# A change to a kernel

A Trainium2 kernel in Tile for eight cores. Each change is traced through the code before it is run; then its result is given, and at the end why.

## The inputs

From the reference program:

~~~python
D_MODEL = 1024
BATCH = 1
SEQ = 512
DEPTH = 2
N_EVEN = (DEPTH + 1) // 2
N_ODD = DEPTH // 2
EPS = 1e-6
GLA_HEADS = 4
GLA_DK = 64
GLA_DV = 128
GLA_RANK = 16
GLA_TAU = 16.0
GLA_CHUNK = 64
GLA_QK = GLA_HEADS * GLA_DK
GLA_V = GLA_HEADS * GLA_DV
SWA_HEADS = 8
SWA_KV_HEADS = 2
SWA_HEAD_DIM = 64
SWA_GROUP = SWA_HEADS // SWA_KV_HEADS
WINDOW = 128
SWA_BLOCK = 128
SWA_Q = SWA_HEADS * SWA_HEAD_DIM
SWA_KV = SWA_KV_HEADS * SWA_HEAD_DIM
N_BUCKETS = 32
MAX_DISTANCE = 128
IN_SPLITS = (GLA_QK, GLA_QK, GLA_V, GLA_V, GLA_RANK, SWA_Q, SWA_KV, SWA_KV)
IN_COLS = GLA_QK + GLA_QK + GLA_V + GLA_V + GLA_RANK + SWA_Q + SWA_KV + SWA_KV
MIX_OUT = GLA_V + SWA_Q
POOL_WINDOWS = (2, 4, 8, 16)
POOL_GROUP = D_MODEL // 4
D_FF = 4 * D_MODEL
kernel_name = "hybrid_gla_swa_pool_adaln"
_drawn_inputs = setup_float32
def setup_float32(seed: int = 0) -> dict:
    key = jax.random.key(0)
    ks = jax.random.split(key, 17)
    f32 = jnp.float32
    nrm = lambda k, s: jax.random.normal(k, s, f32)
    return {
        "x": nrm(ks[0], (BATCH, SEQ, D_MODEL)),
        "c": nrm(ks[1], (BATCH, D_MODEL)),
        "norm_w": 1.0 + 0.05 * nrm(ks[2], (DEPTH, 2, D_MODEL)),
        "ada_w": nrm(ks[3], (DEPTH, 2, D_MODEL, 3 * D_MODEL)) * (0.5 * D_MODEL ** -0.5),
        "ada_b": 0.01 * nrm(ks[4], (DEPTH, 2, 3 * D_MODEL)),
        "attn_w_in": nrm(ks[5], (N_EVEN, D_MODEL, IN_COLS)) * D_MODEL ** -0.5,
        "gla_w_gate": nrm(ks[6], (N_EVEN, GLA_RANK, GLA_QK)) * GLA_RANK ** -0.5,
        "gla_b_gate": 0.1 * nrm(ks[7], (N_EVEN, GLA_QK)),
        "gla_norm_w": 1.0 + 0.05 * nrm(ks[8], (N_EVEN, GLA_DV)),
        "attn_sinks": 0.5 * nrm(ks[9], (N_EVEN, SWA_HEADS)),
        "attn_w_out": nrm(ks[10], (N_EVEN, MIX_OUT, D_MODEL)) * MIX_OUT ** -0.5,
        "rel_bias": 0.5 * nrm(ks[11], (N_BUCKETS, SWA_HEADS)),
        "pool_w": nrm(ks[12], (N_ODD, 4, POOL_GROUP, POOL_GROUP)) * POOL_GROUP ** -0.5,
        "pool_scale": 1.0 + 0.1 * nrm(ks[13], (N_ODD, D_MODEL)),
        "mlp_w1": nrm(ks[14], (DEPTH, D_MODEL, D_FF)) * D_MODEL ** -0.5,
        "mlp_w2": nrm(ks[15], (DEPTH, D_FF, D_MODEL)) * D_FF ** -0.5,
        "final_norm_w": 1.0 + 0.05 * nrm(ks[16], (D_MODEL,)),
    }
def setup_float32(seed=0):
    import zlib
    import numpy as np
    out = dict(_drawn_inputs(seed))
    spreads = {}
    factors = {'gla_b_gate': 7.136,
     'gla_norm_w': 7.063,
     'attn_sinks': 8.0,
     'rel_bias': 2.931,
     'pool_scale': 3.237}
    for name, (base, spread) in spreads.items():
        noise = np.random.default_rng([zlib.crc32(name.encode()), seed]).standard_normal(out[name].shape)
        drawn = base * np.exp(spread * noise) if base else spread * noise
        out[name] = __import__('jax').numpy.asarray(drawn.astype(out[name].dtype))
    for name, factor in factors.items():
        out[name] = (out[name] * factor).astype(out[name].dtype)
    return out
def setup_inputs():
    return {k: jnp.asarray(v).astype(jnp.bfloat16) for k, v in setup_float32(0).items()}
~~~

## The kernel

This version passes the check below.

~~~python
import numpy as np
import ml_dtypes
import concourse.bass as bass
from concourse import mybir
A = mybir.AluOpType
AF = mybir.ActivationFunctionType
AX = mybir.AxisListType
BF = mybir.dt.bfloat16
F32 = mybir.dt.float32
U16 = mybir.dt.uint16
ALL = [list(range(8))]
EIGHT = ("core_a", "core_b", "hbm")
NH = 2
T = 256
NB = 2
NCH = 4
TS = 32
HALO = 16
W = TS + HALO
EPS = 1e-6
NEG = -1e30
def input_shard_spec():
    return {
        "ada_w": (None, None, None, EIGHT),
        "ada_b": (None, None, EIGHT),
        "attn_sinks": (None, EIGHT),
        "rel_bias": (None, EIGHT),
        "attn_w_out": (None, None, EIGHT),
        "mlp_w1": (None, None, EIGHT),
        "mlp_w2": (None, EIGHT, None),
    }
def _t5_bucket(dist):
    d = np.maximum(dist, 1).astype(np.float64)
    large = 16 + (np.log(d / 16) / np.log(128 / 16) * 16).astype(np.int32)
    large = np.minimum(large, 31)
    return np.where(dist < 16, dist, large).astype(np.int32)
def _tables():
    tab = np.zeros((128, 712), np.float32)
    idn, oh, msk = tab[:, 0:128], tab[0:33, 128:512], tab[:, 512:712]
    idn[:] = np.eye(128)
    msk[:, 192:200] = (np.arange(8)[None, :] == np.arange(128)[:, None] // 16)
    j = np.arange(128)[:, None] % 64
    msk[:, 0:64] = (np.arange(64)[None, :] >= j)
    msk[:, 64:192] = np.eye(128)[::-1]
    m = np.arange(384)
    dist = 255 - m
    ok = (dist >= 0) & (dist < 128)
    bk = _t5_bucket(np.maximum(dist, 0))
    oh[0:32] = (bk[None, :] == np.arange(32)[:, None]) & ok[None, :]
    oh[32] = np.where(ok, 0.0, NEG)
    cnt = np.ones((8 * NH, 8 * TS), np.float32)
    for hf in range(NH):
        for r in range(8):
            t = hf * T + r * TS + np.arange(TS)
            for c in range(8):
                w = 2 << (c // 2)
                cnt[hf * 8 + r, c * TS:(c + 1) * TS] = -1.0 / np.minimum(t + 1, w)
    b = ml_dtypes.bfloat16
    return tab.astype(b), cnt.astype(b)
def kernel(tc, ins, outs):
    nc = tc.nc
    out = outs[0]
    pid = nc.partition_id()
    V, S, G, PE, SP = nc.vector, nc.scalar, nc.gpsimd, nc.tensor, nc.sync
    tab_np, cnt_np = _tables()
    tab_d = nc.inline_tensor(tab_np, name="const_tab")
    cnt_d = nc.inline_tensor(cnt_np, name="cnt_tab")
    ET = mybir.EngineType
    with tc.manual_schedule(engines={ET.PE, ET.Activation, ET.DVE}), \
            tc.sbuf_pool(name="sb", bufs=1) as sb, tc.sbuf_pool(name="wk", bufs=2) as wk, \
            tc.psum_pool(name="pa", bufs=2) as pa, tc.psum_pool(name="ps", bufs=6) as ps:
        def bank(shape, dt=F32, name="bank"):
            return ps.tile(shape, dt, name=name, tag="bank")
        def accb(shape, name):
            return pa.tile(shape, F32, name=name, tag="acc")
        def tl(shape, dt, name, tag=None):
            return sb.tile(shape, dt, name=name, tag=tag or name)
        share = {"L1": "lg", "rs1": "og", "x4": "pr", "fin": "osq", "xq4": "xq", "x3b": "U"}
        def wt(shape, dt, name):
            return wk.tile(shape, dt, name=name, tag=share.get(name, name))
        def after(inst, dep):
            if dep is not None:
                tc.add_manual_dep(inst.ins, dep.ins.name, mybir.DependencyInfo(mybir.DependencyClass.Sync, mybir.DependencyReason.DATA), reason="pace")
            return inst
        def ld(dst, src, dep=None, q=None):
            return after((q or SP).dma_start(out=dst, in_=src), dep)
        def col(ap):
            return ap.rearrange("(p o) -> p o", o=1)
        S.preload_act_table_set("natural_log_exp_and_others")
        c_sb = tl([128, 8], BF, "c_sb")
        ld(c_sb[:], ins["c"][0, :].rearrange("(p k) -> p k", p=128))
        tab = tl([128, 712], BF, "tab")
        ident, oh, msk = tab[:, 0:128], tab[0:33, 128:512], tab[:, 512:712]
        h64 = (pid // 2) * 64
        wg = tl([128, 64], BF, "wg")
        ld(wg[:], ins["gla_w_gate"][0, :, bass.ds(h64, 64)].unsqueeze(0).to_broadcast([8, 16, 64]), q=S)
        vec = tl([44, 128], BF, "vec")
        ld(vec[32:44, :], ins["ada_b"].rearrange("l s (j p) -> (l s j) p", p=128), q=S)
        ld(vec[0:32, :], ins["norm_w"].rearrange("l s (k p) -> (l s k) p", p=128), q=S)
        xs = tl([128, 4, 1024], BF, "xs", "bigA")
        xv = ins["x"][0].rearrange("(n p) d -> p n d", p=128)
        ld(xs[:, 0:2], xv[:, 0:2])
        ada0 = tl([128, 8, 384], BF, "ada0", "ada0")
        ld(ada0[:], ins["ada_w"][0, 0].rearrange("(p k) n -> p k n", p=128))
        ld(tab[:], tab_d[:, :])
        wv = ins["attn_w_in"][0].rearrange("(k p) n -> p k n", p=128)
        h64 = (pid // 2) * 64
        wlr = tl([128, 8, 16], BF, "wlr")
        ld(wlr[:], wv[:, :, 1536:1552])
        Win = tl([128, 8, 9, 64], BF, "Win", "bigD")
        for n in (2, 3):
            ld(xs[:, n], xv[:, n])
        rel = tl([33, 1], BF, "rel")
        V.memset(rel[32:33, :], 1.0)
        ld(rel[0:32, :], ins["rel_bias"][:, :], q=S)
        mask = msk[:, 0:64].bitcast(U16)
        flip = msk[:, 64:192]
        bd = tl([128, 8, 64], BF, "bd")
        G.tensor_tensor(out=bd[:], in0=wg[:].unsqueeze(1).to_broadcast([128, 8, 64]), in1=msk[:, 192:200].unsqueeze(2).to_broadcast([128, 8, 64]), op=A.mult)
        bg = tl([128, 1], BF, "bg")
        V.memset(bg[:], 0.0)
        ld(bg[0:64, :], col(ins["gla_b_gate"][0, bass.ds(h64, 64)]), q=G)
        epst = tl([128, 1], F32, "epst")
        V.memset(epst[:], EPS)
        ones1 = tl([128, 128], BF, "ones1")
        V.memset(ones1[:], 1.0)
        ones_dv = tl([128, 128], BF, "ones_dv")
        V.memset(ones_dv[:], 1.0 / 128)
        ones_d = tl([128, 128], BF, "ones_d")
        V.memset(ones_d[:], 1.0 / 1024)
        reset = tl([64, 512], F32, "reset")
        V.memset(reset[:], 1.0)
        V.memset(reset[:].rearrange("p (n c) -> p n c", c=64)[:, :, 0:1], 0.0)
        zero = tl([128, 128], BF, "zero")
        V.memset(zero[:], 0.0)
        bandA = tl([128, 2, 256], BF, "bandA")
        V.memset(bandA[:, 0, 0:128], NEG)
        def warm(n, early=False):
            wb = bank([128, 512], name="warm")
            for _ in range(n):
                if early:
                    PE.matmul(wb[:], lhsT=ones1[:], rhs=ones1[:].unsqueeze(1).to_broadcast([128, 4, 128]), start=True, stop=True)
                else:
                    PE.matmul(wb[:], lhsT=ident, rhs=tab[:, 0:512], start=True, stop=True)
        def allgather(dst, src, pat, stream):
            with tc.collective(replica_groups=ALL, shared_outs=[dst], sems=1, stream=stream) as cc:
                n = cc.remote_dma_broadcast_einops(dst, src, remote_sem=cc.sems[0], repeat=pat)
                cc.wait_inc(cc.sems[0], n, acquire=[dst])
        ce = tl([128, 8], F32, "ce")
        S.activation(out=ce[:], in_=c_sb[:], func=AF.Exp, scale=-1.0)
        cd = tl([128, 8], F32, "cd")
        V.tensor_scalar(out=cd[:], in0=ce[:], scalar1=1.0, scalar2=None, op0=A.add)
        V.reciprocal(out=cd[:], in_=cd[:])
        sc = tl([128, 8], BF, "sc")
        V.tensor_tensor(out=sc[:], in0=cd[:], in1=c_sb[:], op=A.mult)
        vecT = None
        def load_vecT():
            nonlocal vecT
            vecT_p = bank([128, 44], BF, "vecT_p")
            PE.transpose(vecT_p[:], vec[:], ident[0:44, 0:44])
            vecT = tl([128, 60], F32, "vecT")
            V.tensor_copy(vecT[:, 0:44], vecT_p[:])
        mods = [None] * 4
        Avec = [None] * 4
        ada123 = tl([128, 3, 8, 384], BF, "ada123", "ada123")
        ada = [ada0[:]] + [ada123[:, i] for i in range(3)]
        def gemv(idx, name, now=True):
            n = len(idx)
            p = accb([128, 3 * n], "gemv_p") if False else bank([128, 3 * n], F32, "gemv_p")
            for a, i in enumerate(idx):
                for j in range(3):
                    for k in range(8):
                        PE.matmul(p[:, 3 * a + j:3 * a + j + 1], lhsT=ada[i][:, k, j * 128:(j + 1) * 128],
                                  rhs=sc[:, k:k + 1], start=(k == 0), stop=(k == 7))
            snd = tl([128, 3 * n], F32, "snd" + name)
            rcv = tl([128, 8, 3 * n], F32, "rcv" + name)
            def send():
                dep = V.tensor_tensor(out=snd[:], in0=p[:], in1=vecT[:, 32 + 3 * idx[0]:32 + 3 * idx[0] + 3 * n], op=A.add)
                allgather(rcv[:], snd[:], "R p f -> S p R f", "m")
                return dep
            def finish():
                for a, i in enumerate(idx):
                    m = tl([128, 24], F32, f"mod{i}")
                    V.tensor_copy(m[:].rearrange("p (r j) -> p r j", j=3), rcv[:, :, 3 * a:3 * a + 3])
                    mods[i] = m
                    av = tl([128, 8], F32, f"A{i}")
                    V.scalar_tensor_tensor(out=av[:], in0=m[:, 8:16], scalar=1.0, in1=vecT[:, 8 * i:8 * i + 8], op0=A.add, op1=A.mult)
                    Avec[i] = av
            return (send() if now else send), finish
        ssq = tl([128, 4], F32, "ssq")
        rst0 = tl([128, 4], F32, "rst0")
        bst = tl([128, 2, 2, 6], F32, "bst")
        lst0 = tl([128, 4], F32, "lst0")
        xn = tl([128, 4, 1024], BF, "xn", "bigB")
        xT = [None] * 2
        warm(8, True)
        ext = tl([1, 384], BF, "ext")
        band_ld = lambda: ld(bandA[:, 1, :], bass.AP(ext.tensor, ext[:].offset, [list(ext[:].ap[0]), [1, 128], [1, 256]]), q=G)
        def stats_dve(n2, q):
            b = (1, 2)[n2]
            V.bn_stats(out=bst[:, n2, q, :], in_=xs[:, b, q * 512:(q + 1) * 512])
            if q == 1:
                mv = tl([128, 2], F32, f"mv{n2}")
                V.bn_aggr(out=mv[:], in_=bst[:, n2])
                V.scalar_tensor_tensor(out=ssq[:, b:b + 1], in0=mv[:, 0:1], scalar=mv[:, 0:1], in1=mv[:, 1:2], op0=A.mult, op1=A.add)
        def stats_act(n2):
            a = (0, 3)[n2]
            junk = tl([128, 1024], BF, "junk", "sg")
            S.activation(out=junk[:], in_=xs[:, a, :], func=AF.Square, scale=1.0 / 32, accum_out=ssq[:, a:a + 1])
        def rstd(n2):
            sl = slice(2 * n2, 2 * n2 + 2)
            S.activation(out=lst0[:, sl], in_=ssq[:, sl], func=AF.Ln, bias=epst[:, 0:1])
            S.activation(out=rst0[:, sl], in_=lst0[:, sl], func=AF.Exp, scale=-0.5)
        def norm0(n2, ns=(0, 1)):
            for n in [2 * n2 + i for i in ns]:
                V.tensor_scalar(out=xn[:, n, :], in0=xs[:, n, :], scalar1=rst0[:, n:n + 1], scalar2=None, op0=A.mult)
        def norm(n2, n):
            if xT[n2] is None:
                b0, b1 = [bank([128, 4, 256], BF, "xT_p") for _ in range(2)]
                b2 = bank([128, 1, 256], BF, "xT_p") if n2 == 0 else b1[:, 3:4]
                xT[n2] = [b0[:, k] for k in range(4)] + [b1[:, k] for k in range(3)] + [b2[:, 0]]
            for k in range(8):
                PE.transpose(xT[n2][k][:, (n % 2) * 128:(n % 2) * 128 + 128], xn[:, n, k * 128:(k + 1) * 128], ident)
        def evac(n2, dve, act):
            ts = slice(n2 * T, n2 * T + T)
            for k in dve:
                V.tensor_scalar(out=hT[:, k, ts], in0=xT[n2][k], scalar1=Avec[0][:, k:k + 1], scalar2=mods[0][:, k:k + 1], op0=A.mult, op1=A.add)
            for k in act:
                S.activation(out=hT[:, k, ts], in_=xT[n2][k], func=AF.Identity, scale=Avec[0][:, k:k + 1], bias=mods[0][:, k:k + 1])
        stats_act(0)
        stats_dve(0, 0)
        stats_dve(0, 1)
        rstd(0)
        warm(4, True)
        gemv0, mod0_finish = gemv([0], "a", False)
        load_vecT()
        dep0 = gemv0()
        norm0(0)
        wl_p = bank([128, 128], BF, "wlrT_p")
        PE.transpose(wl_p[:], wlr[:].rearrange("p k r -> p (k r)"), ident)
        ep = bank([1, 384], F32, "ext_p")
        PE.matmul(ep[:], lhsT=rel[:], rhs=oh, start=True, stop=True)
        wlrT = tl([128, 128], BF, "wlrT")
        S.copy(wlrT[:], wl_p[:])
        S.copy(ext[:], ep[:])
        band_ld()
        norm(0, 0)
        wp = bank([128, 8, 64], F32, "wp")
        PE.matmul(wp[:], lhsT=wlrT[:], rhs=bd[:], start=True, stop=True)
        S.copy(Win[:, :, 7, :], wp[:])
        norm(0, 1)
        warm(3)
        oth = pid + 1 - (pid % 2) * 2
        for blk, off in ((8, pid * 64 + 1024), (2, h64 + 256), (3, (pid // 4) * 64 + 2064), (0, h64), (1, pid * 64 + 1552),
                         (4, oth * 64 + 512), (5, pid * 64 + 512), (6, (pid // 4) * 64 + 2192)):
            ld(Win[:, :, blk, :], wv[:, :, bass.ds(off, 64)], dep0)
        gnw = tl([128, 1], BF, "gnw")
        ld(gnw[64:128, :], col(ins["gla_norm_w"][0, bass.ds((pid % 2) * 64, 64)]), q=G)
        sink = tl([128, 1], BF, "sink")
        ld(sink[:], ins["attn_sinks"][0:1, 0:1].to_broadcast([128, 1]), q=G)
        vec2 = tl([16, 128], BF, "vec2")
        ld(vec2[0:8, :], ins["final_norm_w"].rearrange("(k p) -> k p", p=128), q=G)
        ld(vec2[8:16, :], ins["pool_scale"][0].rearrange("(k p) -> k p", p=128), q=G)
        wout = tl([128, 8, 128], BF, "wout")
        wov = ins["attn_w_out"][0]
        def ld_ada(i, dep):
            ld(ada[i], ins["ada_w"][i // 2, i % 2].rearrange("(p k) n -> p k n", p=128), dep)
        w1 = [tl([128, 8, 512], BF, f"w1_{l}") for l in range(2)]
        w2 = [tl([128, 4, 1024], BF, f"w2_{l}") for l in range(2)]
        def ld_w1(l, dep, ks=range(8)):
            k = slice(ks[0], ks[-1] + 1)
            ld(w1[l][:, k, :], ins["mlp_w1"][l].rearrange("(k p) n -> p k n", p=128)[:, k, :], dep)
        def ld_w2(l, dep, ms=range(4)):
            m = slice(ms[0], ms[-1] + 1)
            ld(w2[l][:, m, :], ins["mlp_w2"][l].rearrange("(m p) n -> p m n", p=128)[:, m, :], dep)
        ld_ada(1, dep0)
        ld(wout[64:128, :, :], wov[0:512, :].rearrange("(r p) n -> p r n", p=64), dep0)
        ld(wout[0:64, :, :], wov[512:1024, :].rearrange("(r p) n -> p r n", p=64), dep0)
        ld_w1(0, dep0)
        pw = tl([128, 4, 2, 256], BF, "pw")
        ic = tl([128, NH, 8, TS], BF, "ic")
        xo = tl([128, 4, 128], BF, "xo")
        G.tensor_copy(xo[:], xs[:, :, bass.ds(pid * 128, 128)])
        hT = tl([128, 8, 512], BF, "hT", "bigC")
        mod0_finish()
        stats_dve(1, 0)
        evac(0, (0, 1, 2, 3, 7), (4, 5, 6))
        stats_act(1)
        stats_dve(1, 1)
        bgf = tl([128, 1], F32, "bgf")
        G.tensor_copy(bgf[:], bg[:])
        G.tensor_copy(bandA[:, 0, 128:256], bandA[:, 1, 128:256])
        skT = tl([128, 128 + 512], BF, "skT")
        Vt = tl([128, 4, 192], BF, "Vt")
        Z = tl([64, 8, 128], F32, "Zst", "Z")
        stb = tl([64, 8, 128], BF, "stbt", "stb")
        aT = tl([128, 4, 128], BF, "aT")
        G.memset(aT[:], 0.0)
        XT1 = tl([128, 8, HALO + 512], BF, "XT1")
        G.memset(XT1[:, :, 0:HALO], 0.0)
        Uall = tl([128, NH, 8, T], BF, "Uall", "bigE")
        xres = tl([128, 512], BF, "xres")
        gnf = tl([128, 1], F32, "gnf")
        sinkf = tl([128, 1], F32, "sinkf")
        G.tensor_copy(sinkf[:], sink[:])
        G.tensor_copy(gnf[64:128, :], gnw[64:128, :])
        sps = [accb([128, 2, 256], "s_p") for _ in range(2)]
        ab = tl([128, 512], F32, "abt", "ab")
        mn = tl([128, 512], F32, "mn")
        ls = tl([128, 512], F32, "ls")
        sq = tl([128, 512], BF, "sq")
        bs, eb, enb = tl([64, 512], F32, "bs"), tl([64, 512], F32, "eb"), tl([64, 512], F32, "enb")
        qt, kt = tl([64, 512], BF, "qt"), tl([64, 512], BF, "kt")
        qtd = tl([64, 512], BF, "qtd")
        sg = tl([128, 512], F32, "sg", "sg")
        gsl = tl([128, 512], F32, "gsl")
        p3s, p2s, p1s = [None] * 2, [None] * 2, [None] * 2
        hs = [slice(h * T, h * T + T) for h in range(2)]
        order = ((0, 4, 1, 5, 2, 6, 3, 7), (0, 4, 1, 5, 2, 6, 3, 7))
        def proj(ps_, h, i, part=(0, 8)):
            if part[0] == 0:
                ps_[h] = bank([128, T], name="proj")
            for a in range(*part):
                k = order[h][a]
                PE.matmul(ps_[h][:], lhsT=Win[:, k, i:i + 2, :], rhs=hT[:, k, hs[h]], start=(a == 0), stop=(a == 7))
        def gate1(h):
            t, p = hs[h], p3s[h]
            S.activation(out=ab[:, t], in_=p[:], func=AF.Abs, bias=bgf[:, 0:1])
            S.activation(out=ab[:, t], in_=ab[:, t], func=AF.Exp, scale=-1.0)
            V.tensor_scalar(out=mn[:, t], in0=p[:], scalar1=bgf[:, 0:1], scalar2=0.0, op0=A.add, op1=A.min)
        def gate1b(h):
            S.activation(out=gsl[64:128, hs[h]], in_=p3s[h][64:128, :], func=AF.Copy, scale=gnf[64:128, 0:1])
        def gate2(h):
            t = hs[h]
            S.activation(out=ab[:, t], in_=ab[:, t], func=AF.Ln, bias=1.0)
            V.tensor_tensor(out=ls[:, t], in0=mn[:, t], in1=ab[:, t], op=A.subtract)
        def gate3(h):
            t = hs[h]
            S.activation(out=sg[64:128, t], in_=ls[64:128, t], func=AF.Exp)
            G.tensor_tensor(out=gsl[64:128, t], in0=gsl[64:128, t], in1=sg[64:128, t], op=A.mult)
        def keys(h):
            S.copy(skT[64:128, 128 + h * T:128 + h * T + T], p2s[h][64:128, :])
        def queries(h):
            S.activation(out=sq[64:128, hs[h]], in_=p1s[h][64:128, :], func=AF.Copy, scale=0.125)
        def scan(h):
            t = slice(h * T, h * T + T)
            V.tensor_tensor_scan(out=bs[:, t], data0=reset[:, t], data1=ls[0:64, t], initial=0.0, op0=A.mult, op1=A.add)
        def exps(h):
            t = slice(h * T, h * T + T)
            S.activation(out=enb[:, t], in_=bs[:, t], func=AF.Exp, scale=-1.0 / 16)
            S.activation(out=eb[:, t], in_=bs[:, t], func=AF.Exp, scale=1.0 / 16)
        def mk_k(h):
            t = slice(h * T, h * T + T)
            V.tensor_tensor(out=kt[:, t], in0=p2s[h][0:64, :], in1=enb[:, t], op=A.mult)
        def mk_q(h):
            t = slice(h * T, h * T + T)
            V.scalar_tensor_tensor(out=qt[:, t], in0=p1s[h][0:64, :], scalar=0.125, in1=eb[:, t], op0=A.mult, op1=A.mult)
            decayed(h)
        def decayed(h):
            n0 = 4 * h + (h == 0)
            n = 4 * h + 4 - n0
            v = lambda t_, o: t_[:, (n0 + o) * 64:(n0 + o + n) * 64].rearrange("p (n c) -> p n c", c=64)
            G.tensor_tensor(out=v(qtd, 0), in0=v(qt, 0), in1=v(eb, -1)[:, :, 63:64].to_broadcast([64, n, 64]), op=A.mult)
        def values(b, act=True):
            pv = bank([128, 192], name="pv")
            for k in range(8):
                PE.matmul(pv[:], lhsT=hT[:, k, b * 128:(b + 1) * 128], rhs=Win[:, k, 4:7, :], start=(k == 0), stop=(k == 7))
            if act:
                S.copy(Vt[:, b, :], pv[:])
            else:
                return lambda: V.tensor_copy(Vt[:, b, :], pv[:])
        pr, pT, mx, nm, sm, se, den, U, dsb, apb, opb = ([None] * 2 for _ in range(11))
        def scores(h):
            sp_ = sps[h]
            for j in range(2):
                b = 2 * h + j
                lq = sq[64:128, b * 128:(b + 1) * 128]
                if b == 0:
                    PE.matmul(sp_[:, j, 128:256], lhsT=lq, rhs=skT[64:128, 128:256], start=False, stop=False)
                else:
                    PE.matmul(sp_[:, j, :], lhsT=lq, rhs=skT[64:128, b * 128:b * 128 + 256], start=False, stop=(j == 1))
        def smax(h):
            mx[h], nm[h], sm[h], se[h] = (wt([128, 2], F32, n) for n in ("mx", "nm", "sm", "se"))
            V.tensor_reduce(out=mx[h][:], in_=sps[h][:], axis=AX.X, op=A.max)
        def smax2(h):
            V.tensor_scalar(out=nm[h][:], in0=mx[h][:], scalar1=sinkf[:, 0:1], scalar2=-1.0, op0=A.max, op1=A.mult)
        def soft(h, js=range(2)):
            if js[0] == 0:
                pr[h] = wt([128, 2, 256], BF, "pr")
            for j in js:
                S.activation(out=pr[h][:, j, :], in_=sps[h][:, j, :], func=AF.Exp, bias=nm[h][:, j:j + 1], accum_out=sm[h][:, j:j + 1])
            if js[-1] == 1:
                S.activation(out=se[h][:], in_=nm[h][:], func=AF.Exp, bias=sinkf[:, 0:1])
        def soft2(h):
            den[h] = wt([128, 2], F32, "den")
            V.tensor_tensor(out=den[h][:], in0=sm[h][:], in1=se[h][:], op=A.add)
            V.reciprocal(out=den[h][:], in_=den[h][:])
            for j in range(2):
                V.tensor_scalar(out=pr[h][:, j, :], in0=pr[h][:, j, :], scalar1=den[h][:, j:j + 1], scalar2=None, op0=A.mult)
        tps = [None] * 2
        def soft3(h, now=True):
            tp = tps[h] = bank([128, 4, 128], BF, "pT_p")
            for j in range(4):
                PE.transpose(tp[:, j, :], pr[h][:, j // 2, (j % 2) * 128:(j % 2) * 128 + 128], ident)
            if now:
                soft3b(h)
        def soft3b(h):
            pT[h] = wt([128, 4, 128], BF, "pT")
            (V.tensor_copy if h == 0 else S.copy)(pT[h][:], tps[h][:])
        def swa_out(h):
            U[h] = wt([128, T], BF, "U")
            swo = bank([64, T], name="swo")
            for j in range(2):
                b = 2 * h + j
                o_ = swo[:, j * 128:(j + 1) * 128]
                if b > 0:
                    PE.matmul(o_, lhsT=Vt[:, b - 1, 128:192], rhs=pT[h][:, 2 * j, :], start=True, stop=False)
                PE.matmul(o_, lhsT=Vt[:, b, 128:192], rhs=pT[h][:, 2 * j + 1, :], start=(b == 0), stop=True)
            S.copy(U[h][0:64, :], swo[:])
        def warm_abk(n):
            for _ in range(n):
                PE.matmul(sps[0][:, 0, :], lhsT=ident, rhs=tab[:, 0:256], start=True, stop=True)
        ken, abk, obs, ogs, lgs = ([None] * 2 for _ in range(5))
        def k_tr(h):
            kTp = bank([128, 2, 64], BF, "kTp")
            for j in range(2):
                b = 2 * h + j
                PE.transpose(kTp[:, j, :], kt[:, b * 128:(b + 1) * 128], ident[0:64, 0:64])
            ken[h] = wt([128, 2, 64], BF, "ken")
            V.tensor_copy(ken[h][:], kTp[:])
        def a_mm(h):
            abk[h] = bank([128, 6, 64], name="a_p")
            apb[h] = abk[h][:, 0:2, :]
            for n in range(4):
                pp = (n % 2) * 64
                cs = slice(h * T + n * 64, h * T + (n + 1) * 64)
                PE.matmul(apb[h][pp:pp + 64, n // 2, :], lhsT=kt[:, cs], rhs=qt[:, cs], start=True, stop=True)
        def ds_mm(h, js=range(2)):
            if js[0] == 0:
                dso = bank([64, 2, 128], name="ds_p")
                dsb[h] = (abk[h][0:64, 2:6, :].rearrange("p (a b) c -> p a (b c)", a=2), dso)
            for j in js:
                b = 2 * h + j
                for o in range(2):
                    PE.matmul(dsb[h][o][:, j, :], lhsT=ken[h][64 * o:64 * o + 64, j, :], rhs=Vt[64 * o:64 * o + 64, b, 0:128], start=True, stop=True)
        def state(g):
            if g == 7:
                return
            h, n = g // 4, g % 4
            d = dsb[h][n % 2][:, n // 2, :]
            if g == 0:
                V.tensor_copy(Z[:, 0, :], d)
            else:
                V.scalar_tensor_tensor(out=Z[:, g, :], in0=Z[:, g - 1, :], scalar=eb[:, g * 64 - 1:g * 64], in1=d, op0=A.mult, op1=A.add)
            G.tensor_copy(stb[:, g + 1, :], Z[:, g, :])
        def amask(h, i):
            pp = 64 * i
            V.copy_predicated(aT[pp:pp + 64, 2 * h:2 * h + 2, pp:pp + 64], mask[pp:pp + 64, :].unsqueeze(1).to_broadcast([64, 2, 64]), apb[h][pp:pp + 64])
        def o_mm(h, now=True):
            obs[h] = bank([128, T], name="o_p")
            op = obs[h][:]
            for j in range(2):
                b = 2 * h + j
                PE.matmul(op[:, j * 128:(j + 1) * 128], lhsT=Vt[:, b, 0:128], rhs=aT[:, b, :], start=True, stop=False)
                for i in range(2):
                    n = 2 * b + i
                    if n > 0:
                        PE.matmul(op[:, j * 128 + i * 64:j * 128 + (i + 1) * 64], lhsT=stb[:, n, :], rhs=qtd[:, n * 64:(n + 1) * 64], start=False, stop=(i == 1))
            def square():
                osq = wt([128, T], BF, "osq")
                S.activation(out=osq[:], in_=op, func=AF.Square)
                return osq
            return square() if now else square
        def o_gate(h):
            ogs[h] = wt([128, T], F32, "og")
            V.tensor_tensor(out=ogs[h][64:128, :], in0=obs[h][64:128, :], in1=gsl[64:128, h * T:h * T + T], op=A.mult)
        def o_rstd(h, osq):
            mb = bank([128, T], name="oms_p")
            PE.matmul(mb[:], lhsT=ones_dv[:], rhs=osq[:], start=True, stop=True)
            lg = lgs[h] = wt([128, T], F32, "lg")
            S.activation(out=lg[64:128, :], in_=mb[64:128, :], func=AF.Ln, bias=epst[64:128, 0:1])
            S.activation(out=lg[64:128, :], in_=lg[64:128, :], func=AF.Exp, scale=-0.5)
        def o_send(h):
            pace = V.tensor_tensor(out=U[h][64:128, :], in0=ogs[h][64:128, :], in1=lgs[h][64:128, :], op=A.mult)
            allgather(Uall[:, h], U[h][:], "R p f -> S p R f", h)
            return pace
        proj(p3s, 0, 7)
        gate1(0)
        proj(p2s, 0, 2)
        gate2(0)
        scan(0)
        proj(p1s, 0, 0)
        keys(0)
        rstd(1)
        queries(0)
        norm0(1, (0,))
        exps(0)
        PE.matmul(sps[0][:], lhsT=flip, rhs=bandA[:], start=True, stop=False)
        PE.matmul(sps[1][:], lhsT=flip, rhs=bandA[:, 1:2, :].to_broadcast([128, 2, 256]), start=True, stop=False)
        scores(0)
        mk_k(0)
        mk_q(0)
        gate1b(0)
        gate3(0)
        smax(0)
        smax2(0)
        values(0)
        k_tr(0)
        a_mm(0)
        amask(0, 0)
        amask(0, 1)
        soft(0, (0,))
        values(1)
        norm0(1, (1,))
        soft(0, (1,))
        ds_mm(0, (0,))
        norm(1, 2)
        ds_mm(0, (1,))
        gemv1, mod1_finish = gemv([1], "b", False)
        state(0)
        state(1)
        state(2)
        gemv1()
        q0 = o_mm(0)
        soft2(0)
        o_gate(0)
        soft3(0)
        norm(1, 3)
        o_rstd(0, q0)
        swa_out(0)
        evac(1, (0, 1), (4,))
        pace = o_send(0)
        proj(p3s, 1, 7, (0, 2))
        evac(1, (2, 3), (5, 6, 7))
        evac(1, (2, 3), (6, 7))
        ld_ada(2, pace)
        tpo = bank([128, 512], BF, "xo_p")
        for n in range(4):
            PE.transpose(tpo[:, n * 128:(n + 1) * 128], xo[:, n, :], ident)
        mod1_finish()
        state(3)
        proj(p3s, 1, 7, (2, 8))
        S.copy(xres[:], tpo[:])
        gown = tl([128, 1], F32, "gown")
        G.tensor_copy(gown[:], mods[0][:, bass.ds(pid + 16, 1)])
        def run(g):
            for _ in g:
                pass
        rall = tl([8, 512], BF, "rall")
        yo = [None] * 2
        def out_mm(h):
            y = yo[h] = bank([128, T], name="y_p")
            for r in range(8):
                PE.matmul(y[:], lhsT=wout[:, r, :], rhs=Uall[:, h, r, :], start=(r == 0), stop=(r == 7))
            return y
        def outproj(h):
            t0 = h * T
            y = yo[h] or out_mm(h)
            xb = wt([128, T], BF, "x1b")
            V.scalar_tensor_tensor(out=xb[:], in0=y[:], scalar=gown[:, 0:1], in1=xres[:, t0:t0 + T], op0=A.mult, op1=A.add)
            xq = wt([128, T], BF, "xq")
            pace = S.activation(out=xq[:], in_=xb[:], func=AF.Square)
            yield pace
            rp = bank([1, T], name="row_p")
            PE.matmul(rp[:], lhsT=ones_d[:, 0:1], rhs=xq[:], start=True, stop=True)
            rw = wt([1, T], BF, "rw")
            pace = S.copy(rw[:], rp[:])
            xdst = XT1[:, :, HALO + t0:HALO + t0 + T]
            rdst = rall[:, t0:t0 + T]
            with tc.collective(replica_groups=ALL, shared_outs=[xdst, rdst], sems=2, stream=h) as cc:
                n0 = cc.remote_dma_broadcast_einops(xdst, xb[:], remote_sem=cc.sems[0], repeat="R p f -> S p R f")
                n1 = cc.remote_dma_broadcast_einops(rdst, rw[:], remote_sem=cc.sems[1], repeat="R p f -> S (R p) f")
                cc.wait_inc(cc.sems[0], n0, acquire=[xdst])
                cc.wait_inc(cc.sems[1], n1, acquire=[rdst])
            yield pace
        sw = [tl([128, 4], F32, f"sw{l}") for l in range(2)]
        def scale_w1(l, ks=range(8), act=False, pool=False):
            i = 2 * l + 1
            for k in ks:
                w = w1[l][:, k, :]
                if pool:
                    G.tensor_tensor(out=w, in0=w, in1=Avec[i][:, k:k + 1].to_broadcast([128, 512]), op=A.mult)
                elif act or (l == 1 and k >= 6):
                    S.activation(out=w, in_=w, func=AF.Copy, scale=Avec[i][:, k:k + 1])
                else:
                    V.tensor_scalar(out=w, in0=w, scalar1=Avec[i][:, k:k + 1], scalar2=None, op0=A.mult)
        def shift_col(l):
            sh = tl([128, 8], BF, f"shb{l}")
            V.tensor_copy(sh[:], mods[2 * l + 1][:, 0:8])
            return sh
        def shift_mm(l, sh):
            cp = bank([128, 4], name="sw_p")
            for m in range(4):
                for k in range(8):
                    i = PE.matmul(cp[:, m:m + 1], lhsT=w1[l][:, k, m * 128:(m + 1) * 128], rhs=sh[:, k:k + 1], start=(k == 0), stop=(k == 7))
                    if k == m == 0:
                        first_mm[l] = i
            return lambda: V.tensor_copy(sw[l][:], cp[:])
        pwp = tl([128, 4, 2, 256], BF, "pwp", "Z")
        pgate = tl([128, 8], BF, "pgate")
        def pgate_col():
            V.tensor_tensor(out=pgate[:], in0=mods[2][:, 16:24], in1=vecT[:, 52:60], op=A.mult)
        def prep_pool0():
            tp_ = bank([8, 128], BF, "pgT_p")
            PE.transpose(tp_[:], pgate[:], ident)
            pgT = tl([8, 128], BF, "pgT")
            S.copy(pgT[:], tp_[:])
            return pgT
        pgb = [None] * 2
        def pool_gate(g2):
            pgb[g2] = bank([128, 2, 256], name="pg_p")
            for c in range(4):
                i = 4 * g2 + c
                PE.matmul(pgb[g2][:, c // 2, (c % 2) * 128:(c % 2) * 128 + 128], lhsT=ident[0:8, i:i + 1].to_broadcast([8, 128]), rhs=dg[:], start=True, stop=True)
        def pool_w(g):
            for k in range(2):
                V.scalar_tensor_tensor(out=pwp[:, g, k, :], in0=pw[:, g, k, :], scalar=Avec[2][:, 2 * g + k:2 * g + k + 1], in1=pgb[g // 2][:, g % 2, :], op0=A.mult, op1=A.mult)
        H = tl([128, NH, 4, T], BF, "H", "ada0")
        P0 = tl([128, NH, 2, 8, 4, W], BF, "P0", "bigD")
        S0 = tl([128, NH, 2, 8, 4, W], BF, "S0", "bigE")
        XT3 = tl([128, NH, 2, 8, 4, TS], BF, "XT3", "bigC")
        RSB = tl([128, NH, 8, TS], F32, "RSB")
        P1 = tl([128, NH, 4, 8, 2, TS], BF, "P1", "bigA")
        S1 = tl([128, NH, 4, 8, 2, TS], BF, "S1", "bigB")
        OG = tl([128, NH, 8, 256], BF, "OG", "ada123")
        X = [None] * 2
        first_mm = [None, None]
        class Mlp:
            def __init__(self, l, h):
                self.l, self.h, self.z_, self.ys = l, h, [None] * 4, [None] * 8
                self.rl = [None] * 4
                t0 = h * T
                if l == 0:
                    self.xr = lambda k: XT1[:, k, HALO + t0:HALO + t0 + T]
                else:
                    self.xr = lambda k: XT3[:, h, k // 4, :, k % 4, :]
                    self.rs = RSB[:, h]
                self.P = (P0 if l == 0 else P1)[:, h]
                self.D = (S0 if l == 0 else S1)[:, h]
            def z(self, *ms, ks=range(8)):
                l, h = self.l, self.h
                for m in ms:
                    if ks[0] == 0:
                        self.z_[m] = bank([128, T], name="z_p")
                    for k in ks:
                        first_mm[l] = PE.matmul(self.z_[m][:], lhsT=w1[l][:, k, m * 128:(m + 1) * 128], rhs=self.xr(k), start=(k == 0), stop=(k == 7))
            def stat(self):
                h = self.h
                msp = bank([128, T], name="ms1_p")
                L = wt([128, T], F32, "L1")
                rs = wt([128, T], F32, "rs1")
                PE.matmul(msp[:], lhsT=ones1[0:8, :], rhs=rall[:, h * T:h * T + T], start=True, stop=True)
                S.activation(out=L[:], in_=msp[:], func=AF.Ln, bias=epst[:, 0:1])
                S.activation(out=rs[:], in_=L[:], func=AF.Exp, scale=-0.5)
                self.rs = rs[:].rearrange("p (s t) -> p s t", t=TS)
            def sq(self, *ms):
                for m in ms:
                    S.activation(out=H[:, self.h, m, :], in_=self.rl[m][:], func=AF.Square)
            def ev(self, *ms, act=True):
                for m in ms:
                    z = self.z_[m]
                    st = lambda a: a.rearrange("p (s t) -> p s t", t=TS)
                    zn = wt([128, T], BF, "zn")
                    V.tensor_tensor(out=st(zn[:]), in0=st(z[:]), in1=self.rs, op=A.mult)
                    rl = self.rl[m] = wt([128, T], BF, "rl")
                    V.tensor_scalar(out=rl[:], in0=zn[:], scalar1=sw[self.l][:, m:m + 1], scalar2=0.0, op0=A.add, op1=A.max)
                    if act:
                        self.sq(m)
            def ymm(self, cs, ms):
                for c in cs:
                    if self.ys[c] is None:
                        self.ys[c] = bank([128, T], name="y_p")
                    for m in ms:
                        first_mm[self.l] = PE.matmul(self.ys[c][:], lhsT=w2[self.l][:, m, c * 128:(c + 1) * 128], rhs=H[:, self.h, m, :], start=(m == 0), stop=(m == 3))
            def y(self, *c2s):
                l, h, P = self.l, self.h, self.P
                o = HALO if l == 0 else 0
                gate = mods[2 * l + 1]
                for c2 in c2s:
                    if l == 0 and c2 == 0:
                        if h == 0:
                            G.memset(P[:, :, 0, :, 0:HALO], 0.0)
                        else:
                            G.tensor_copy(P[:, :, 0, :, 0:HALO], P0[:, 0, :, 7, :, TS:W])
                    if c2 == 0:
                        self.ymm(range(2), range(3))
                        self.ymm(range(2), (3,))
                    elif self.ys[2 * c2] is None:
                        self.ymm((2 * c2, 2 * c2 + 1), range(4))
                    for j in range(2):
                        c = 2 * c2 + j
                        yv = self.ys[c][:].rearrange("p (s t) -> p s t", t=TS)
                        Pc = P[:, c // 4, :, c % 4, o:o + TS] if l == 0 else P[:, c // 2, :, c % 2, :]
                        if j == 0:
                            V.tensor_scalar(out=Pc, in0=yv, scalar1=gate[:, 16 + c:17 + c], scalar2=None, op0=A.mult)
                        else:
                            S.activation(out=Pc, in_=yv, func=AF.Copy, scale=gate[:, 16 + c:17 + c])
                    if l == 0 and c2 % 2 == 1:
                        g = c2 // 2
                        (G if g == 0 else V).tensor_copy(P[:, g, 1:8, :, 0:HALO], P[:, g, 0:7, :, TS:W])
            def send(self):
                P, D, h = self.P, self.D, self.h
                n = 2 if self.l == 0 else 4
                dst = [D[:, g] for g in range(n)]
                with tc.collective(replica_groups=ALL, shared_outs=dst, sems=n, stream=h) as cc:
                    ns = [cc.remote_dma_broadcast_einops(dst[g], P[:, g], remote_sem=cc.sems[g], rearrange="R p S c t -> S p R c t") for g in range(n)]
                    for g in range(n):
                        cc.wait_inc(cc.sems[g], ns[g], acquire=[dst[g]])
        def mixer(h):
            t0 = h * T
            xw = wt([128, 8, W], BF, "xw")
            G.tensor_copy(xw[:], XT1[:, :, bass.ds(pid * TS + t0, W)])
            xq = wt([128, 8, W], BF, "xq2")
            x2 = tl([128, 8, TS], F32, f"x2_{h}")
            gs = [slice(4 * g, 4 * g + 4) for g in range(2)]
            xp = [accb([128, 4, W], "X") for _ in range(2)]
            for g in range(2):
                PE.matmul(xp[g][:], lhsT=ident, rhs=xw[:, gs[g]], start=True, stop=False)
                for r in range(8):
                    PE.matmul(xp[g][:], lhsT=ident, rhs=S0[:, h, g, r], start=False, stop=(r == 7))
                S.activation(out=xq[:, gs[g]], in_=xp[g][:], func=AF.Square)
                yield
            msp = bank([128, W], name="ms2_p")
            for c in range(8):
                PE.matmul(msp[:], lhsT=ones_d[:], rhs=xq[:, c, :], start=(c == 0), stop=(c == 7))
            L = wt([128, W], F32, "L2")
            S.activation(out=L[:], in_=msp[:], func=AF.Ln, bias=epst[:, 0:1])
            rs = wt([128, W], F32, "rs2")
            S.activation(out=rs[:], in_=L[:], func=AF.Exp, scale=-0.5)
            xh = wt([128, 8, W], BF, "xh")
            for g in (1, 0):
                V.tensor_tensor(out=xh[:, gs[g]], in0=xp[g][:], in1=rs[:].unsqueeze(1).to_broadcast([128, 4, W]), op=A.mult)
            for g in (1, 0):
                S.copy(x2[:, gs[g]], xp[g][:, :, HALO:W])
            yield
            yp = [bank([128, 4, TS], name="yp") for _ in range(2)]
            def pool_mm(g, src, last):
                for c in range(4 * g, 4 * g + 4):
                    for k in range(2):
                        PE.matmul(yp[g][:, c % 4, :], lhsT=pwp[:, c // 2, k, (c % 2) * 128:(c % 2) * 128 + 128], rhs=src(2 * (c // 2) + k),
                                  start=False, stop=(last and k == 1 and c % 4 == 3))
            for g in range(2):
                PE.matmul(yp[g][:], lhsT=zero[:], rhs=ident, start=True, stop=False)
                pool_mm(g, lambda k: xh[:, k, HALO:W], False)
            fin = wt([128, 8, TS], BF, "fin")
            t2, t4, t8 = wt([128, 6, W], BF, "t2"), wt([128, 4, W], BF, "t4"), wt([128, 2, W], BF, "t8")
            add = lambda o_, a, b: V.tensor_tensor(out=o_, in0=a, in1=b, op=A.add)
            add(t2[:, :, 1:W], xh[:, 2:8, 1:W], xh[:, 2:8, 0:W - 1])
            add(fin[:, 0:2], xh[:, 0:2, HALO:W], xh[:, 0:2, HALO - 1:W - 1])
            add(t4[:, :, 3:W], t2[:, 2:6, 3:W], t2[:, 2:6, 1:W - 2])
            add(fin[:, 2:4], t2[:, 0:2, HALO:W], t2[:, 0:2, HALO - 2:W - 2])
            add(t8[:, :, 7:W], t4[:, 2:4, 7:W], t4[:, 2:4, 3:W - 4])
            add(fin[:, 4:6], t4[:, 0:2, HALO:W], t4[:, 0:2, HALO - 4:W - 4])
            plb = wt([128, 8, TS], BF, "plb")
            V.tensor_tensor(out=plb[:, 0:4], in0=fin[:, 0:4], in1=ic[:, h, 0:4], op=A.mult)
            add(fin[:, 6:8], t8[:, :, HALO:W], t8[:, :, HALO - 8:W - 8])
            V.tensor_tensor(out=plb[:, 4:8], in0=fin[:, 4:8], in1=ic[:, h, 4:8], op=A.mult)
            yield
            x3 = tl([128, 8, TS], F32, f"x3_{h}")
            X[h] = x3
            x3b = wt([128, 8, TS], BF, "x3b")
            xq3 = wt([128, 8, TS], BF, "xq3")
            for g in range(2):
                pool_mm(g, lambda k: plb[:, k, :], True)
            for g in range(2):
                V.tensor_tensor(out=x3b[:, gs[g]], in0=x2[:, gs[g]], in1=yp[g][:], op=A.subtract)
                S.activation(out=xq3[:, gs[g]], in_=x3b[:, gs[g]], func=AF.Square)
            yield
            m3 = bank([128, TS], name="ms3_p")
            for c in range(8):
                PE.matmul(m3[:], lhsT=ones_d[:], rhs=xq3[:, c, :], start=(c == 0), stop=(c == 7))
            L3 = wt([128, TS], F32, "L3")
            S.activation(out=L3[:], in_=m3[:], func=AF.Ln, bias=epst[:, 0:1])
            r3 = wt([128, TS], F32, "r3")
            S.activation(out=r3[:], in_=L3[:], func=AF.Exp, scale=-0.5)
            dst = [XT3[:, h, 0], XT3[:, h, 1], RSB[:, h]]
            src = [x3b[:, gs[0]], x3b[:, gs[1]], r3[:]]
            pat = ["R p c t -> S p R c t"] * 2 + ["R p f -> S p R f"]
            with tc.collective(replica_groups=ALL, shared_outs=dst, sems=3, stream=h) as cc:
                ns = [cc.remote_dma_broadcast_einops(dst[i], src[i], remote_sem=cc.sems[i], repeat=pat[i]) for i in range(3)]
                for i in range(3):
                    cc.wait_inc(cc.sems[i], ns[i], acquire=[dst[i]])
            yield
            for g in range(2):
                V.tensor_tensor(out=x3[:, gs[g]], in0=x2[:, gs[g]], in1=yp[g][:], op=A.subtract)
            yield
        def final(h):
            fs = [accb([128, 4, TS], "F") for _ in range(2)]
            x4 = wt([128, 8, TS], F32, "x4")
            xq = wt([128, 8, TS], BF, "xq4")
            xf = wt([128, 8, TS], BF, "xf4")
            for g in range(2):
                gg = slice(4 * g, 4 * g + 4)
                for q in range(2):
                    for r in range(8):
                        PE.matmul(fs[g][:, 2 * q:2 * q + 2], lhsT=ident, rhs=S1[:, h, 2 * g + q, r], start=(r == 0), stop=(r == 7))
                V.tensor_tensor(out=x4[:, gg], in0=fs[g][:], in1=X[h][:, gg], op=A.add)
                S.activation(out=xq[:, gg], in_=x4[:, gg], func=AF.Square)
                V.tensor_tensor(out=xf[:, gg], in0=x4[:, gg], in1=vecT[:, 44 + 4 * g:48 + 4 * g].unsqueeze(2).to_broadcast([128, 4, TS]), op=A.mult)
                yield
            tp = bank([128, 2, 128], BF, "ot_p")
            for j in range(4):
                for i in range(2):
                    PE.transpose(tp[32 * j:32 * j + 32, i, :], xf[:, 2 * j + i, :], ident)
            m4 = bank([128, 1], name="ms4_p")
            for j in range(4):
                for c in range(8):
                    PE.matmul(m4[32 * j:32 * j + 32, :], lhsT=xq[:, c, :], rhs=ones_d[:, 0:1], start=(c == 0), stop=(c == 7))
            L4 = wt([128, 1], F32, "L4")
            S.activation(out=L4[:], in_=m4[:], func=AF.Ln, bias=epst[:, 0:1])
            S.activation(out=L4[:], in_=L4[:], func=AF.Exp, scale=-0.5)
            ot = wt([128, 256], BF, "ot")
            V.tensor_scalar(out=ot[:], in0=tp[:].rearrange("p a b -> p (a b)"), scalar1=L4[:, 0:1], scalar2=None, op0=A.mult)
            np_ = 1 + h
            ps_ = [slice(128 // np_ * q, 128 // np_ * (q + 1)) for q in range(np_)]
            dst = [OG[p_, h] for p_ in ps_]
            with tc.collective(replica_groups=ALL, shared_outs=dst, sems=np_, stream=h) as cc:
                ns = [cc.remote_dma_broadcast_einops(dst[q], ot[ps_[q], :], remote_sem=cc.sems[q], repeat="R p f -> S p R f") for q in range(np_)]
                for q in range(np_):
                    cc.wait_inc(cc.sems[q], ns[q], acquire=[dst[q]])
            yield
            for j in range(4):
                (SP if j % 2 == 0 or h == 0 else S).dma_start(
                    out=out[0, h * T:(h + 1) * T, j * 256:(j + 1) * 256].rearrange("(r p) d -> p r d", p=TS), in_=OG[32 * j:32 * j + 32, h])
            yield
        m0A, m0B, m1A, m1B = Mlp(0, 0), Mlp(0, 1), Mlp(1, 0), Mlp(1, 1)
        xA, xB, fA, fB = mixer(0), mixer(1), final(0), final(1)
        sh0 = shift_col(0)
        o0, o1 = outproj(0), outproj(1)
        gate1(1)
        proj(p2s, 1, 2)
        gate2(1)
        scan(1)
        out_mm(0)
        keys(1)
        exps(1)
        next(o0)
        sw0_copy = shift_mm(0, sh0)
        sw0_copy()
        scale_w1(0, (5, 6, 7), pool=True)
        mk_k(1)
        scale_w1(0, range(0, 1))
        proj(p1s, 1, 0)
        queries(1)
        k_tr(1)
        mk_q(1)
        pace = [i for i in o0][-1]
        scores(1)
        smax(1)
        smax2(1)
        values(2)
        ld_w2(0, pace)
        for hf in range(NH):
            ld(ic[:, hf].rearrange("p c t -> p (c t)"), cnt_d[bass.ds(pid + hf * 8, 1), :].to_broadcast([128, 8 * TS]), pace)
        ld_ada(3, pace)
        soft(1)
        gate1b(1)
        gate3(1)
        scale_w1(0, range(1, 5))
        vt3 = values(3, False)
        vt3()
        a_mm(1)
        m0A.z(0, ks=range(0, 3))
        ds_mm(1)
        m0A.z(0, ks=range(3, 8))
        m0A.stat()
        m0A.z(1, ks=range(0, 4))
        state(4)
        amask(1, 0)
        state(5)
        amask(1, 1)
        state(6)
        soft2(1)
        soft3(1)
        q1 = o_mm(1)
        m0A.z(1, ks=range(4, 8))
        m0A.ev(0, act=False)
        o_gate(1)
        o_rstd(1, q1)
        swa_out(1)
        m0A.ev(1, act=False)
        pace = o_send(1)
        ld(pw[:], ins["pool_w"][0].rearrange("g (k p) n -> p g k n", p=128), pace)
        m0A.sq(0, 1)
        m0A.z(2)
        m0A.ev(2)
        m0A.z(3)
        m0A.ev(3)
        gemv23, mod23_finish = gemv([2, 3], "c", False)
        gemv23()
        vecT2_p = bank([128, 16], BF, "vecT2_p")
        PE.transpose(vecT2_p[:], vec2[:], ident[0:16, 0:16])
        V.tensor_copy(vecT[:, 44:60], vecT2_p[:])
        m0A.y(0)
        next(o1)
        m0A.y(1)
        pace = [i for i in o1][-1]
        ld_w1(1, pace, range(0, 4))
        mod23_finish()
        sh1 = shift_col(1)
        pgate_col()
        m0A.y(2)
        dg = prep_pool0()
        m0A.y(3)
        m0A.send()
        pool_gate(0)
        pool_w(0)
        pool_gate(1)
        m0B.stat()
        m0B.z(0)
        m0B.ev(0)
        m0B.z(1)
        ld_w1(1, first_mm[0], range(4, 8))
        m0B.ev(1)
        pool_w(1)
        m0B.z(2)
        ld_w2(1, first_mm[0])
        m0B.ev(2)
        m0B.z(3)
        m0B.ev(3)
        pool_w(2)
        pool_w(3)
        next(xA)
        next(xA)
        m0B.y(0)
        next(xA)
        sw1_copy = shift_mm(1, sh1)
        sw1_copy()
        scale_w1(1, range(3))
        m0B.y(1)
        m0B.ymm((4, 5), range(4))
        next(xA)
        m0B.y(2)
        next(xA)
        scale_w1(1, range(3, 6))
        m0B.y(3)
        m0B.send()
        next(xA)
        next(xA)
        scale_w1(1, range(6, 8))
        next(xB)
        m1A.z(0)
        m1A.ev(0)
        m1A.z(1)
        next(xB)
        m1A.ev(1)
        m1A.z(2)
        next(xB)
        m1A.ev(2)
        m1A.z(3)
        m1A.ev(3)
        next(xB)
        m1A.y(0)
        next(xB)
        m1A.y(1)
        next(xB)
        m1A.y(2, 3)
        next(xB)
        m1A.send()
        for m in range(4):
            m1B.z(m)
            m1B.ev(m)
            if m == 2:
                next(fA)
        next(fA)
        m1B.y(0)
        run(fA)
        m1B.y(1)
        m1B.y(2, 3)
        m1B.send()
        next(fB)
        warm(4)
        run(fB)
~~~

## The check

Each version is built for the chip and then run in the instruction-level simulator with its race detector on. The run must end, and the outputs must be finite and agree with the reference within bounds. A version can fail by a data race, a semaphore race, a deadlock, NaN or inf, wrong values, a read of memory that it has not written, or a refusal by the build. The simulator fills memory that was never written with NaN and refuses most reads of bytes that still belong to an earlier tile. Tile gives a tile its slot at its first write; tiles of one tag take their slots in the order in which the code first writes them, while other ready work may be reordered; a deadlock over slots is found when the kernel is built.

## Change 1, to the kernel above

~~~diff
--- before.py
+++ after.py
@@ -437,17 +437,18 @@
                 PE.matmul(apb[h][pp:pp + 64, n // 2, :], lhsT=kt[:, cs], rhs=qt[:, cs], start=True, stop=True)
         def ds_mm(h, js=range(2)):
             if js[0] == 0:
-                dso = bank([64, 2, 128], name="ds_p")
-                dsb[h] = (abk[h][0:64, 2:6, :].rearrange("p (a b) c -> p a (b c)", a=2), dso)
+                dsb[h] = [abk[h][0:64, 2:6, :].rearrange("p (a b) c -> p a (b c)", a=2), None]
+            if js[-1] == 1:
+                dsb[h][1] = bank([64, 2, 128], name="ds_p")
             for j in js:
                 b = 2 * h + j
                 for o in range(2):
-                    PE.matmul(dsb[h][o][:, j, :], lhsT=ken[h][64 * o:64 * o + 64, j, :], rhs=Vt[64 * o:64 * o + 64, b, 0:128], start=True, stop=True)
+                    PE.matmul(dsb[h][j][:, o, :], lhsT=ken[h][64 * o:64 * o + 64, j, :], rhs=Vt[64 * o:64 * o + 64, b, 0:128], start=True, stop=True)
         def state(g):
             if g == 7:
                 return
             h, n = g // 4, g % 4
-            d = dsb[h][n % 2][:, n // 2, :]
+            d = dsb[h][n // 2][:, n % 2, :]
             if g == 0:
                 V.tensor_copy(Z[:, 0, :], d)
             else:
@@ -520,15 +521,18 @@
         state(0)
         state(1)
         state(2)
+        norm(1, 3)
+        q0 = o_mm(0, False)
+        soft2(0)
+        evac(1, (), (4,))
+        q0 = q0()
+        soft3(0, False)
+        o_gate(0)
+        soft3b(0)
+        o_rstd(0, q0)
         gemv1()
-        q0 = o_mm(0)
-        soft2(0)
-        o_gate(0)
-        soft3(0)
-        norm(1, 3)
-        o_rstd(0, q0)
         swa_out(0)
-        evac(1, (0, 1), (4,))
+        evac(1, (0, 1), ())
         pace = o_send(0)
         proj(p3s, 1, 7, (0, 2))
         evac(1, (2, 3), (5, 6, 7))
~~~

### Trace

**Step 1. Hunks in order.**
- `ds_mm`, allocation: `dsb[h]` becomes a list. Element 0 is the `abk[h][0:64, 2:6, :]` view, element 1 is None until a call with `js[-1] == 1` makes the `ds_p` tile (tag "bank", 6 slots).
- `ds_mm`, matmul: output `dsb[h][o][:, j, :]` becomes `dsb[h][j][:, o, :]`.
- `state`: the read becomes `dsb[h][n // 2][:, n % 2, :]`.
- Main sequence: `norm(1, 3)`, `o_mm(0, False)`, `soft2`, `evac(1, (), (4,))`, the square, `soft3`, `o_gate`, `soft3b` and `o_rstd` now come before `gemv1()`. The later `evac` loses its ACT part for k=4.

**Step 2. Index agreement of `ds_mm` and `state`.** Chunk n of half h is pair j = n // 2, half-block o = n % 2. Trip n=0 is written at `dsb[h][0][:, 0, :]` and read at [0][:, 0, :]. Trip n=1 is written at [0][:, 1, :] and read there. Trip n=3 is written at [1][:, 1, :] and read there. For h=1 the last used is g=6, n=2, at [1][:, 0, :]. The view over `2:6` is 4×64 columns, that is [64, 2, 128], the same shape as `ds_p`. The values agree.

**Step 3. Is element 1 ever None at use?** `ds_mm(0, (0,))` has js[-1]=0, so only j=0 runs, and `dsb[h][0]` is a real view. `ds_mm(0, (1,))` has js[0]=1 and js[-1]=1, so it makes the tile before its matmuls. `ds_mm(1)` with range(2) meets both conditions. `state(2)` comes after both calls. No name is missing.

**Step 4. Which PE rows and which bank does each matmul use?** The operands are `lhsT=ken[h][64 * o:64 * o + 64, j, :]` and `rhs=Vt[64 * o:64 * o + 64, b, 0:128]`. So o=0 contracts over partitions 0-63 (row tile at 0), and o=1 over 64-127 (row tile at 64). The output is M=64 on partitions 0-63 in both cases, the same column tile, quadrants 0 and 1.

Before the change, o selected the tile: row tile 0 always wrote the `abk` bank, and row tile 64 always wrote the `ds_p` bank. After the change, j selects it. Run by hand for h=0:
- j=0, o=0: rows 0-63, bank of `abk[0]`, columns 128-255.
- j=0, o=1: rows 64-127, bank of `abk[0]`, columns 256-383.
- j=1, o=0: rows 0-63, bank of `ds_p`, columns 0-127.
- j=1, o=1: rows 64-127, bank of `ds_p`, columns 128-255.

In each pair, two matmuls adjacent on the PE queue come from disjoint row tiles and write one bank × quadrants 0-1.

Does anything order the two writes? Both are TensorE instructions, and the columns differ, so no data dependency holds the second. Matmuls on different row groups run concurrently in the array, a few nanoseconds apart, so queue order does not separate their PSUM writes. The Trainium skill, on the PSUM page, states that different row tiles may not access the same PSUM bank at the same time, that software must synchronise them, and that two such writes into one bank × quadrant raise `PSUM_COLLISION` at four or more fp32 columns. Here each writes 128. Tile's own dependencies give two TensorE instructions queue order only, which does not suffice across row tiles of one tiling mode in one bank and quadrant. The printed code places no instruction between `o=0` and `o=1`. This suspicion leads to a failure: a PSUM bank conflict at `ds_mm(0, (0,))`, again at `ds_mm(0, (1,))` and in `ds_mm(1)`.

**Step 5. Could an earlier writer of the `abk` bank already mix row tiles?** `a_mm` uses `kt[:, cs]` and `qt[:, cs]`, 64 partitions from 0, so row tile 0, on column tiles 0 and 64. Together with the old o=0 writes, every matmul into that bank used row tile 0. `scores` uses rows 64-127 after a full 128-row `flip` matmul in its bank, so its row groups overlap that matmul's. `o_mm` mixes 128-row matmuls with `stb` on rows 0-63, which overlap too. The disjoint-row pair in one bank is new.

**Step 6. Slots of tag "bank".** After the change the order is `abk`, pv (`values(1)`), two `xT_p`, `ds_p`, `gemv_p`, `o_p`, `pT_p`, `oms_p`. At the first write of `pT_p`, live tiles are two `xT_p`, `ds_p`, `gemv_p` and `o_p`; with `pT_p` that is six. `abk` is released by `state(1)`, which is earlier on DVE and waits only on earlier PE work. `oms_p` waits for `o_p` or `pT_p`: `o_gate` and `soft3b` on DVE and the square on ACT precede `o_rstd` in program order. `gemv1()` then frees its tile before `swo`. No cycle over slots appears.

**Step 7. Moved reads.** `norm(1, 3)` needs `xn[:, 3]`, written by `norm0(1, (1,))` earlier. `evac(1, (), (4,))` reads `xT[1][4]` after both `norm(1, 2)` and `norm(1, 3)` have filled its 256 columns. `hT` k=4 is thus written before `proj(p3s, 1, 7, (0, 2))`, which reads k=0 and 4. `q0` becomes the square closure and is called before `o_rstd(0, q0)`. `soft3b(0)` finds `tps[0]` set. `mod1_finish()` still follows `gemv1()`. These close.

**Step 8. Weighing.** The index swap keeps the arithmetic right and the reordering is sound, so no deadlock, missing write or wrong index is expected. The fault is the swap itself: it puts two row tiles, issued back to back and unordered, into one bank and the same quadrants. It is met on every schedule, since PE order is fixed by the manual schedule. The forecast is a reported PSUM bank conflict between the o=0 and o=1 matmuls of `ds_mm(0, (0,))`.

Verdict before the run: it fails with a data race (chance of passing: 8 in 100).

### Result

The version failed with a data race.

~~~text
concourse.bass_interp.WorkerRaceCondition: Worker process crashed during simulation: 1 (exit code 1), 2 (exit code 1), 3 (exit code 1), 4 (exit code 1), 5 (exit code 1), 6 (exit code 1), 7 (exit code 1), 8 (exit code 1)
Worker 1 raised bass_rust.PsumBankConflict: PSUM bank conflict (core 0): PE WRITE(a_p_417) and the earlier PE WRITE(a_p_417) both use PSUM bank 3, partitions 0-31, and nothing orders them: the earlier instruction is PE instruction #220 and engine PE is only synchronized with PE instructions through #202. PSUM collision: two Tensor Engine matmuls from different row tiles (stationary operands at SBUF partitions 0 and 64, tiling mode 64x64) write the same PSUM bank quadrant (partitions 0-63 and 0-63) without ordering. The PE array runs different row tiles of one tiling mode concurrently; on trn2  [cut]
Prior Instruction I-439 :  PE Matmult wait:S[Activation_88]>=23 out=[dt.float32@a_p_417_set+128:[[384, 64], [1, 128]]] in=[dt.bfloat16@Vt_319_set:[[768, 64], [1, 128]], dt.bfloat16@ken_415_set:[[128, 64], [1, 64]]] start_tensor_calc=True stop_tensor_calc=True tile_size=(64, 64) tile_position=(0, 0) ldweights=False  layer=timed_kernel
Current Instruction I-440 :  PE Matmult out=[dt.float32@a_p_417_set+256:[[384, 64], [1, 128]]] in=[dt.bfloat16@Vt_319_set+49152:[[768, 64], [1, 128]], dt.bfloat16@ken_415_set+8192:[[128, 64], [1, 64]]] start_tensor_calc=True stop_tensor_calc=True tile_size=(64, 64) tile_position=(64, 0) ldweights=False  update:S[PE_88]+=2 layer=timed_kernel
Prior Instruction Traceback:
File "kernel.py", line 517, in kernel
ds_mm(0, (0,))
File "kernel.py", line 446, in ds_mm
PE.matmul(dsb[h][j][:, o, :], lhsT=ken[h][64 * o:64 * o + 64, j, :], rhs=Vt[64 * o:64 * o + 64, b, 0:128], start=True, stop=True)
~~~

## Trying a fix

Step 4 found it: I-439 (stationary at partition 0) and I-440 (at 64) are o=0 and o=1 of `ds_mm(0, (0,))` in a_p_417, bank 3. Each row tile needs its own bank: `o` must select it, `state` must match, and `ds_p` must exist from the first call.

~~~diff
--- before.py
+++ after.py
@@ -439,15 +439,14 @@
             if js[0] == 0:
                 dsb[h] = [abk[h][0:64, 2:6, :].rearrange("p (a b) c -> p a (b c)", a=2), None]
-            if js[-1] == 1:
                 dsb[h][1] = bank([64, 2, 128], name="ds_p")
             for j in js:
                 b = 2 * h + j
                 for o in range(2):
-                    PE.matmul(dsb[h][j][:, o, :], lhsT=ken[h][64 * o:64 * o + 64, j, :], rhs=Vt[64 * o:64 * o + 64, b, 0:128], start=True, stop=True)
+                    PE.matmul(dsb[h][o][:, j, :], lhsT=ken[h][64 * o:64 * o + 64, j, :], rhs=Vt[64 * o:64 * o + 64, b, 0:128], start=True, stop=True)
         def state(g):
             if g == 7:
                 return
             h, n = g // 4, g % 4
-            d = dsb[h][n // 2][:, n % 2, :]
+            d = dsb[h][n % 2][:, n // 2, :]
             if g == 0:
                 V.tensor_copy(Z[:, 0, :], d)
~~~

Row tile 0 writes only `abk`, row tile 64 only `ds_p`, and `state` reads the same places. The new order of the main sequence stays. The risk is the six bank slots: `pT_p` joins two `xT_p`, `ds_p`, `gemv_p` and `o_p`, so it needs `abk` released by `state(2)`, which is earlier on DVE. `oms_p` follows the readers of `pT_p` and `o_p`. No cycle appears, so a pass is likely. Chance of passing: 87 in 100.

The patched version passed the check.

The pass confirms the cure: `o` again gives each row tile of `ds_mm` its own PSUM tile, and the check stays as it was. No order is added. The patch gives up the grouping by `j` and the late first write of `ds_p`, and keeps the reordered sequence around `gemv1()`. The patch's three edits (the allocation, the matmul's output, the read in `state`) ran only together, so none is proven alone, and the patched version was not run on a chip.

## Why change 1 failed

The deciding rule is on the Trainium skill's PSUM page: different row tiles must not write one bank and quadrant at the same time, and software has to keep them apart. Before the change, `dsb[h][o]` protected these lines by giving each row tile its own tile.

A chip would be harmed: the page reports error 1004 for such pairs at four or more fp32 columns. This kernel on a chip: not run.

The trace in hindsight. The forecast of the trace was right, and step 4 decided it by following `o` from the operand partitions to the bank.

Step 6 says `state(1)` "waits only on earlier PE work". It also reads `scalar=eb[:, g * 64 - 1:g * 64]`, which ACT writes in `exps(0)`. That write comes earlier too, so the slot argument stands.

The conflicts named in `ds_mm(0, (1,))` and `ds_mm(1)` follow from the same line, but the failing run stopped before them. A deadlock over slots is found when the kernel is built, and the failing version reached the simulation, which bears out step 6. That run settled nothing about the values. The patched version passes with the moved `o_mm`, `soft3` and `gemv1()` sequence, which bears out step 7, although its `ds_p` is first written before the two `xT_p` tiles and its `abk` is held until `state(2)`.

To carry over. When a change re-indexes which PSUM tile a matmul writes, check whether matmuls from different row tiles that nothing orders now share a bank and quadrant. Disjoint columns and PE queue order do not protect them.
